# A change to a kernel

A Trainium2 kernel in raw Bass. Each change is traced through the code before it is run; then its result is given, and at the end why.

## The inputs

From the reference program:

~~~python
D_MODEL = 2048
BATCH = 1
SEQ = 256
DEPTH = 1
ATTN_HEADS = 8
ATTN_HEAD_DIM = 128
ATTN_WIDTH = ATTN_HEADS * ATTN_HEAD_DIM
DILATED_PATTERNS = ((128, 1), (512, 4), (2048, 16))
Q_BLOCK = 128
ROPE_THETA = 500000.0
ROT_DIM = ATTN_HEAD_DIM // 4
HGRN_HEADS = 8
HGRN_EXPAND = 128
HGRN_HEAD_V = 128
HGRN_KEY_WIDTH = HGRN_HEADS * HGRN_EXPAND
HGRN_VAL_WIDTH = HGRN_HEADS * HGRN_HEAD_V
HGRN_CHUNK = 64
MIX_WIDTH = ATTN_WIDTH + HGRN_VAL_WIDTH
IN_WIDTH = 3 * ATTN_WIDTH + 2 * HGRN_KEY_WIDTH + 2 * HGRN_VAL_WIDTH
D_FF = 5632
CONV_WIDTH = 3
N_MOD = 6
EPS = 1e-6
kernel_name = "hybrid_dilated_swa_hgrn2_convffn_adaln"
_drawn_inputs = setup_inputs
def setup_inputs(seed: int = 0) -> dict:
    key = jax.random.key(seed)
    ks = jax.random.split(key, 16)
    f32 = jnp.float32
    nrm = lambda k, shape, s: jax.random.normal(k, shape, f32) * s
    x = jax.random.normal(ks[0], (BATCH, SEQ, D_MODEL), f32)
    c = jax.random.normal(ks[1], (BATCH, D_MODEL), f32)
    offset = jax.random.randint(ks[2], (BATCH, 1), 0, 1024, dtype=jnp.int32)
    positions = offset + jnp.arange(SEQ, dtype=jnp.int32)[None, :]
    return {
        "x": x,
        "c": c,
        "positions": positions,
        "w_ada": nrm(ks[3], (DEPTH, D_MODEL, N_MOD * D_MODEL), 0.5 * D_MODEL ** -0.5),
        "b_ada": nrm(ks[4], (DEPTH, N_MOD * D_MODEL), 0.01),
        "norm1_w": 1.0 + nrm(ks[5], (DEPTH, D_MODEL), 0.02),
        "w_in": nrm(ks[6], (DEPTH, D_MODEL, IN_WIDTH), D_MODEL ** -0.5),
        "lb_logits": nrm(ks[7], (DEPTH + 1, HGRN_KEY_WIDTH), 0.5),
        "gnorm_w": 1.0 + nrm(ks[8], (DEPTH, HGRN_HEAD_V), 0.02),
        "w_out": nrm(ks[9], (DEPTH, MIX_WIDTH, D_MODEL), MIX_WIDTH ** -0.5),
        "norm2_w": 1.0 + nrm(ks[10], (DEPTH, D_MODEL), 0.02),
        "w_up": nrm(ks[11], (DEPTH, D_MODEL, 2 * D_FF), D_MODEL ** -0.5),
        "conv_w": nrm(ks[12], (DEPTH, CONV_WIDTH, 2 * D_FF), CONV_WIDTH ** -0.5),
        "conv_b": nrm(ks[13], (DEPTH, 2 * D_FF), 0.01),
        "w_down": nrm(ks[14], (DEPTH, D_FF, D_MODEL), D_FF ** -0.5),
        "final_norm_w": 1.0 + nrm(ks[15], (D_MODEL,), 0.02),
    }
def setup_inputs(seed=0):
    import zlib
    import numpy as np
    out = dict(_drawn_inputs(seed))
    spreads = {}
    factors = {'b_ada': 5.189,
     'norm1_w': 8.0,
     'lb_logits': 7.013,
     'gnorm_w': 8.0,
     'norm2_w': 8.0,
     'conv_b': 39.506,
     'final_norm_w': 7.547}
    for name, (base, spread) in spreads.items():
        noise = np.random.default_rng([zlib.crc32(name.encode()), seed]).standard_normal(out[name].shape)
        drawn = base * np.exp(spread * noise) if base else spread * noise
        out[name] = __import__('jax').numpy.asarray(drawn.astype(out[name].dtype))
    for name, factor in factors.items():
        out[name] = (out[name] * factor).astype(out[name].dtype)
    return out
~~~

## The kernel

This version passes the check below. Parts that the changes do not touch are left out, as marked.

~~~python
from contextlib import ExitStack
import numpy as np
import concourse.bass as bass
from concourse import mybir
F32 = mybir.dt.float32
F32R = mybir.dt.float32r
U8 = mybir.dt.uint8
I32 = mybir.dt.int32
ALU = mybir.AluOpType
ACT = mybir.ActivationFunctionType
AX = mybir.AxisListType
P = 128
SEQ, D, FF = 256, 2048, 5632
KT = D // P
TB = SEQ // P
HEADS, DH = 8, 128
# ... lines 17 to 20 left out
SCALE = DH ** -0.5
UW = 512
UK = 2
RING = 4
AHEAD = RING
AW = D // 2
# ... lines 27 to 35 left out
EARLY = 3
CHUNKS, CT = 4, 4
PER_CHUNK = 2 * EARLY
EARLY_UNITS = CHUNKS * PER_CHUNK
BANK = [(2, 0, 4)[n] if n < EARLY else n % 2 * 2 for n in range(NG)]
def unit_of(u):
    if u < EARLY_UNITS:
        return u % PER_CHUNK // 2, u // PER_CHUNK * 2 + u % 2
# ... lines 44 to 50 stand in the diff
HGRN_AT = [8 * (3 + hd) for hd in range(HEADS)]
ATT_AT = (72, 81, 90, 91, 98, 99, 106, 107)
ATT_S = (7, 7, 5, 7, 5, 7, 5, 7)
# ... lines 54 to 59 left out
def piece_steps():
    at = [EARLY_UNITS - 4 + k for k in range(4)]
# ... lines 62 to 65 left out
    for n in range(11, 14):
        at += [8 * n + k for k in (0, 1, 2, 3, 4, 5, 6)]
    return at + [OUT0 + k for k in range(25)]
# ... lines 69 to 75 stand in the diff
FINAL_DVE = ((0, slice(0, 768)), (0, slice(768, 1536)), (0, slice(1536, D)), (1, slice(1536, D)))
FINAL_ACT = ((1, slice(0, 768)), (1, slice(768, 1536)))
class Phase:
# ... lines 79 to 97 left out
class Steps:
    def __init__(self, eng, sem):
        self.eng, self.sem, self.n, self.base = eng, sem, 0, 0
    def do(self, ins):
        ins.then_inc(self.sem, 1)
        self.n += 1
    def wait(self, but=0):
        self.eng.wait_ge(self.sem, self.base + self.n - but)
    def then(self, ins):
        self.do(ins)
        self.wait()
# ... lines 109 to 113 left out
def constants():
    t, s = np.arange(P)[:, None], np.arange(P)[None, :]
    def mult(d):
# ... lines 117 to 125 left out
def build(nc, x, c, positions, w_ada, b_ada, norm1_w, w_in, lb_logits, gnorm_w, w_out,
          norm2_w, w_up, conv_w, conv_b, w_down, final_norm_w, tab_f32, tab_lv, out):
    w_in, w_out, w_up, w_down, w_ada = (w.rearrange("o k n -> (o k) n") for w in (w_in, w_out, w_up, w_down, w_ada))
    x_tok = x.rearrange("o (b p) d -> p (o b) d", p=P)
    out_tok = out.rearrange("o (b p) d -> p (o b) d", p=P)
    x1_dram = nc.dram_tensor("x1_spill", (P, TB, D), F32, kind="Internal").ap()
    with ExitStack() as ctx:
        def at(off, name, shape, dt=F32):
            return nc.alloc_sbuf_tensor_at(name, [P] + shape, dt, offset=BASE + off)
        def sem(name):
            return ctx.enter_context(nc.semaphore(name))
        BASE = 16512
        K = 1024
# ... lines 139 to 142 left out
        xT = at(16 * K, "xT", [KT, SEQ])
        h = at(64 * K, "h", [KT, 2, SEQ], F32R)
        xr = at(64 * K, "xr", [TB, D])
        g2b = at(80 * K, "g2b", [D])
        fnb = at(88 * K, "fnb", [D])
        Z = 96 * K
        pc = at(Z, "pc", [PC_RING, 2, CT * P])
# ... lines 150 to 156 stand in the diff
        proj = at(Z, "proj", [40, SEQ])
        gtok = at(Z + 16 * K, "gtok", [TB, HEADS * DH])
        vtok = at(Z + 40 * K, "vtok", [TB, 2 * HEADS * DH])
# ... lines 160 to 167 left out
        cosr = at(Z + 86 * K + 512, "cosr", [SEQ])
        sinr = at(Z + 87 * K + 512, "sinr", [SEQ])
# ... lines 170 to 193 left out
        Q = Z + 104 * K
        ident = at(Q, "ident", [P])
        ones = at(Q + 512, "ones", [P])
        evt = at(Z + 111 * K + 864 - 4 * K, "evt", [4, SEQ])
        lvl = at(Z + 111 * K + 864 - 4 * K, "lvl", [LEVELS, P])
        NPRM = 65 + 4 * 88
        prm = at(Q + K, "prm", [NPRM])
# ... lines 201 to 204 left out
        n1w, n2w, lbl = prm[:, 16:32], prm[:, 32:48], prm[:, 48:64]
        gn = prm[:, 64:65]
        cw, cb = prm[:, 65:65 + 264], prm[:, 65 + 264:65 + 352]
        csilu = small[:, 0:16]
        A1, B1, A2, B2 = (small[:, 16 + 16 * j:32 + 16 * j] for j in range(4))
        lb, one_lb, lbm = small[:, 80:88], small[:, 88:96], small[:, 96:104]
        lbe = small[:, 104:120]
        ss, rstd = small[:, 120:122], small[:, 122:124]
# ... lines 213 to 215 left out
        epsc = small[:, 130:131]
        epsq = small[:, 131:132]
        oss, ord_ = small[:, 138:154], small[:, 154:170]
        ssg = small[:, 170:178].rearrange("p (b g) -> p b g", b=TB)
        spare = small[:, 178:179]
        ssf = small[:, 179:187].rearrange("p (b g) -> p b g", b=TB)
        sparef = small[:, 187:188]
        b_shift, b_scale = small[:, 192:208], small[:, 208:224]
        gcol, acol = small[:, 224:240], small[:, 240:244]
        bank = ctx.enter_context(nc.psum_tensor("bank", [P, 8, 512], F32))
# ... lines 226 to 241 stand in the diff
        s_a = [sem(f"s_a{j}") for j in range(RING)]
        s_hi = sem("s_hi")
        s_lo = sem("s_lo")
# ... lines 245 to 252 left out
        s_redc = sem("s_redc")
# ... lines 254 to 259 left out
        s_prmT = sem("s_prmT")
        s_prm = sem("s_prm")
        s_csilu = sem("s_csilu")
        s_lbd = sem("s_lbd")
        s_lbe = sem("s_lbe")
        s_lb = sem("s_lb")
        s_ms = sem("s_ms")
        s_rt = sem("s_rt")
        s_xT = sem("s_xT")
        s_xTc = sem("s_xTc")
        s_ht = sem("s_ht")
        s_hhi = sem("s_hhi")
        s_h = sem("s_h")
        s_ang = sem("s_ang")
        s_cs = sem("s_cs")
# ... lines 275 to 298 left out
        s_row = sem("s_row")
# ... lines 300 to 341 left out
        def _(sp):
            def load_first(i):
                if i >= PC_RING:
                    if i - PC_RING in PC_OF_PE:
                        sp.wait_ge(s_pcp, PC_OF_PE.index(i - PC_RING) + 1)
                    else:
                        sp.wait_ge(s_pcd, PC_OF_DVE.index(i - PC_RING) + 1)
                ch, row = i // KT * CT * P, i % KT * P
                src = w_ada[row:row + P, 0:2 * D].rearrange("p (m n) -> p m n", m=2)[:, :, ch:ch + CT * P]
                sp.dma_start(pc[:, i % PC_RING], src).then_inc(s_pc[i % PC_RING], 16)
            def load(v, src):
                if v >= RING:
                    sp.wait_ge(s_lo, v - RING + 1)
                sp.dma_start(wraw[:, v % RING], src.rearrange("(k p) n -> p k n", p=P)).then_inc(s_w[v % RING], 16)
            def load_piece(p):
                mod, half = HALVES[p // 16]
                row = p % 16 * P
                if p < RING:
                    sp.wait_ge(s_h, KT)
                sp.wait_ge(s_ada, p + 1)
                sp.dma_start(araw[:, p % RING],
                             w_ada[row:row + P, mod * D + half * AW:mod * D + (half + 1) * AW]).then_inc(s_a[p % RING], 16)
            def load_in(v):
                n, j = unit_of(v)
# ... lines 366 to 384 stand in the diff
                    load_piece(p)
                    p += 1
                if v < PROJ_UNITS:
                    load_in(v)
# ... lines 389 to 391 left out
            def load_unit(w, unit, slot, k0, col):
                sp.wait_ge(s_lo, unit + (1 - RING))
                src = w[k0:k0 + UK * P, bass.ds(col, UW)].rearrange("(k p) n -> p k n", p=P)
                sp.dma_start(wraw[:, slot], src).then_inc(s_w[slot], 16)
            def load_ada(number, slot, mod, row, half):
                sp.wait_ge(s_ada, number + 1)
                src = w_ada[bass.ds(row, P), mod * D + half * AW:mod * D + (half + 1) * AW]
                sp.dma_start(araw[:, slot], src).then_inc(s_a[slot], 16)
# ... lines 400 to 421 left out
        def _(gp):
# ... lines 423 to 460 left out
            for s in range(UP0):
# ... lines 462 to 474 left out
                if s == 115:
                    gp.wait_ge(s_ao, HEADS)
                    gp.dma_start(x1[:], x_tok).then_inc(s_xre, 16)
                if s == SUM_AT[5] + 3:
                    gp.wait_ge(s_col, 6)
                    init_acc(acc_g2[:], G2, s_accg)
            gp.wait_ge(s_h, 2 * KT)
            gp.dma_start(x1_dram, x1[:]).then_inc(s_spill, 16)
            gp.wait_ge(s_spill, 16)
            gp.wait_ge(s_pe, DOWN.pe0)
            gp.dma_start(xr[:], x1_dram).then_inc(s_xr, 16)
            gp.dma_start(fnb[:], final_norm_w.rearrange("(o d) -> o d", o=1).to_broadcast([P, D])).then_inc(s_xr, 16)
# ... lines 487 to 501 stand in the diff
                    act.wait_ge(s_pe, ready)
# ... lines 503 to 550 stand in the diff
                for q in range(2):
                    src = ps[BANK[n] + q]
                    if name in ("hi", "av"):
                        col = (name == "av") * HEADS * DH + g * UW
                        act.activation(vtok[:, q, col:col + UW], src, ACT.Copy).then_inc(s_ev, 1)
                    elif name == "hg":
                        act.activation(gtok[:, q, g * UW:(g + 1) * UW], src, ACT.Silu).then_inc(s_ev, 1)
                    else:
                        first = SLOT[name] + 4 * g + 2 * q
                        func = {"hq": ACT.Silu, "hf": ACT.Sigmoid, "aq": ACT.Copy, "ak": ACT.Copy}[name]
                        act.activation(proj[:, first:first + 2, :], src.rearrange("p (a t) -> p a t", a=2), func).then_inc(s_ev, 1)
            def x1_squares(g, b):
# ... lines 563 to 565 left out
                act.activation(x1sq[:], x1[:, b, g * UW:(g + 1) * UW], ACT.Square, accum_out=ssg[:, b, g:g + 1]).then_inc(s_x1sq, 1)
            def x1_columns(g):
                for q in range(2):
                    act.wait_ge(s_x1T, 2 * g + q + 1)
                    act.activation(x1T[:, 4 * g + 2 * q:4 * g + 2 * q + 2, :],
                                   ps[4 + 2 * (g % 2) + q].rearrange("p (a t) -> p a t", a=2), ACT.Copy).then_inc(s_x1Tc, 1)
            def gate_diagonals(q):
# ... lines 573 to 575 left out
                for e in range(4):
                    act.activation(gdiag[:, e], ident[:], ACT.Copy, scale=gcol[:, 4 * q + e:4 * q + e + 1]).then_inc(s_gdiag, 1)
            for s in range(PER_CHUNK * (CHUNKS - 1), UP0):
                v = s + AHEAD
                if s < UP0 - 1:
                    hi_part(v % RING, (v // RING + 1) * 16, s + 1)
# ... lines 582 to 587 stand in the diff
                    if s == GATE_AT[q] + 1:
                        act.wait_ge(s_gate, q + 1)
                        if q == 0:
                            act.wait_ge(s_cross, HEADS)
                        act.activation(g1b[:, q * UW:(q + 1) * UW], ps[GATE_BANK[q]], ACT.Copy).then_inc(s_g1, 1)
                        if q < 3:
                            gate_diagonals(q + 1)
                for hd in range(HEADS):
                    s0 = HGRN_AT[hd]
                    if s == s0 - 1:
# ... lines 598 to 600 left out
                        else:
                            act.wait_ge(s_lb, 1)
                        sig = proj[:, HF + hd, :]
                        act.activation(decays(0), sig.rearrange("p (n c) -> p n c", c=2), ACT.Identity,
                                       bias=lb[:, hd:hd + 1], scale=one_lb[:, hd:hd + 1]).then_inc(s_tot, 1)
                    if s == s0:
# ... lines 607 to 609 left out
                        act.activation(ks[:, 0].rearrange("p (n c) -> p n c", c=2), decays(0), ACT.Identity,
                                       bias=ones[:, 0:1], scale=-1.0).then_inc(s_ks, 1)
                    elif s == s0 + 9:
                        act.wait_ge(s_mB, hd + 1)
                        for b in range(TB):
                            for r0, w, col in ((0, 32, 0), (64, 32, 0), (0, 64, 1)):
                                src = ps[5][r0:r0 + w, (2 * col + b) * P + r0 + w:(2 * col + b) * P + r0 + 2 * w]
                                act.activation(amat[r0:r0 + w, b * P + r0 + w:b * P + r0 + 2 * w], src, ACT.Copy).then_inc(s_mC, 1)
                        act.wait_ge(s_cross, hd + 1)
                        act.activation(amat[:, 2 * P:], ps[6][:, 0:P], ACT.Copy).then_inc(s_crossC, 1)
                    elif s == s0 + 11:
                        act.wait_ge(s_o, hd + 1)
                        st.wait()
                        for b in range(TB):
                            st.do(act.activation(osq[:, b], ps[6][:, b * P:(b + 1) * P], ACT.Square,
# ... lines 625 to 631 stand in the diff
                    buf, s0 = ATT_BUF[a], ATT_AT[a]
                    before = [e for e in range(a) if ATT_BUF[e] == buf]
                    if s == s0 + 2:
# ... lines 635 to 637 left out
                        act.activation(prob[buf][:, 0:P], smask[buf][:, 0:P], ACT.Exp, bias=mx[buf][:, 0:1],
                                       scale=SCALE, accum_out=den[buf][:, 0:1]).then_inc(s_prob, 1)
                        act.activation(prob[buf][:, P:], smask[buf][:, P:], ACT.Exp, bias=mx[buf][:, 1:2],
                                       scale=SCALE, accum_out=den[buf][:, 1:2]).then_inc(s_prob, 1)
                    elif s == s0 + 4:
                        act.wait_ge(s_rden, a + 1)
                        act.activation(prob[buf][:, 0:P], prob[buf][:, 0:P], ACT.Copy, scale=rden[buf][:, 0:1]).then_inc(s_pn, 1)
                        act.activation(prob[buf][:, P:], prob[buf][:, P:], ACT.Copy, scale=rden[buf][:, 1:2]).then_inc(s_pn, 1)
                    elif s == s0 + 6:
# ... lines 647 to 649 left out
                        act.activation(probT[buf][:], ps[ATT_S[a]][:, 0:3 * P], ACT.Copy).then_inc(s_pTc, 1)
                    elif s == s0 + 8:
                        act.wait_ge(s_ao, a + 1)
                        act.activation(mhi_a[:, a, :], ps[ATT_O[a]][:, 0:SEQ], ACT.Copy).then_inc(s_amh, 1)
                for half, at_, banks in ((0, 107, (0, 1)), (1, 115, (5, 7))):
                    if s == at_:
                        for q in range(2):
                            act.wait_ge(s_yT, 2 * half + q + 1)
                            act.activation(mhi_h[:, 4 * half + 2 * q:4 * half + 2 * q + 2, :],
                                           ps[banks[q]].rearrange("p (a t) -> p a t", a=2), ACT.Identity,
                                           scale=gn).then_inc(s_hmh, 1)
                for g in range(3):
# ... lines 662 to 668 stand in the diff
            x1_squares(3, 0)
            x1_squares(3, 1)
            act.wait_ge(s_ssum, 1)
            act.activation(rstd, ss, ACT.Sqrt, bias=epsc, scale=1.0 / D).then_inc(s_rt, 1)
# ... lines 673 to 675 left out
            for k in range(KT):
                act.wait_ge(s_ht, KT + k + 1)
                act.activation(h[:, k, 0, :], htmp[:, k % 2], ACT.Identity, bias=B2[:, k:k + 1]).then_inc(s_hhi, 1)
# ... lines 679 to 714 left out
            for g in range(ph.groups):
                for j in range(AHEAD, ph.units + AHEAD):
                    if g == 0 and j == AHEAD:
                        act.wait_ge(s_convg, 11)
                        act.activation(evt[:], bank[:, 4:8, 256:512], ACT.Copy).then_inc(s_evt, 1)
# ... lines 720 to 722 left out
                    if g == 0 and j == AHEAD + 5:
                        act.wait_ge(s_prod, 11)
                        act.activation(act_hi[:, NF - 4:, :], up[:], ACT.Copy).then_inc(s_acthi, 1)
                    if g and j == AHEAD + 2:
                        final_squares(g - 1)
                    if g == 3 and j == AHEAD + 4:
                        act.activation(sparef, epsc, ACT.Sqrt).then_inc(s_sprf, 1)
            final_squares(3)
            act.wait_ge(s_xsum, 1)
            act.activation(rstd, ss, ACT.Sqrt, bias=epsc, scale=1.0 / D).then_inc(s_rt, 1)
            act.wait_ge(s_rs, 1)
            for n, (b, cols) in enumerate(FINAL_ACT):
                act.activation(xr[:, b, cols], xr[:, b, cols], ACT.Copy, scale=ss[:, b:b + 1]).then_inc(s_fina, 1)
                act.wait_ge(s_fina, n + 1)
# ... lines 737 to 760 stand in the diff
                                     csilu[:, r:r + 1], start=(r == PE_TILES[c][0] and k == 0), stop=False,
                                     skip_group_check=True)
                last.then_inc(s_pcp, 1)
            def chunk_columns(c):
                pe.wait_ge(s_pcd, sum(i < (c + 1) * KT for i in PC_OF_DVE))
                for k in range(2 * CT):
                    last = pe.matmul(ps[6 + c % 2][:, k:k + 1], acc_c[:, c % 2, k * P:(k + 1) * P], ones[:, 0:1],
# ... lines 768 to 786 stand in the diff
            def channel_unit(n, j, slot):
                for f in range(4):
                    out = ps[BANK[n] + f // 2][:, f % 2 * SEQ:(f % 2 + 1) * SEQ]
                    cols = slice(f * P, (f + 1) * P)
                    for k in range(UK):
# ... lines 792 to 795 left out
                        last = pe.matmul(out, wlo[:, slot, k, cols], h[:, kk, 0, :], start=False, stop=(kk == KT - 1),
# ... lines 797 to 908 left out
            def gate_rows(q):
                pe.wait_ge(s_gdiag, 4 * q + 4)
                if q == 0:
                    pe.wait_ge(s_mB, HEADS)
                elif q == 1:
                    pe.wait_ge(s_oc, HEADS)
                else:
                    pe.wait_ge(s_amix, q + 1)
                pe.matmul(ps[GATE_BANK[q]], ones[:], gdiag[:].rearrange("p e t -> p (e t)"), start=True, stop=True).then_inc(s_gate, 1)
            def x1_transposes(g):
                if g < 2:
                    pe.wait_ge(s_amix, HEADS)
# ... lines 921 to 924 left out
                for b in range(TB):
                    pe.wait_ge(s_x1, 2 * g + b + 1)
                    for k in range(4):
                        col = k % 2 * SEQ + b * P
                        ins = pe.transpose(ps[4 + 2 * (g % 2) + k // 2][:, col:col + P],
                                           x1[:, b, (4 * g + k) * P:(4 * g + k + 1) * P], ident[:])
                        if b and k % 2:
# ... lines 932 to 938 stand in the diff
                        scores_a(hd)
                    elif s == HGRN_AT[hd] + 7:
                        scores_b(hd)
                    elif s == HGRN_AT[hd] + 10:
                        hgrn_out(hd)
                for a in range(HEADS):
# ... lines 945 to 958 left out
                elif s == 114:
                    pe.wait_ge(s_pTc, HEADS)
                    hgrn_transposes(1, (5, 7))
            for u in range(PROJ_UNITS):
# ... lines 963 to 966 left out
                if n < EARLY:
                    pe.wait_ge(s_h, UK * (j + 1))
                if GROUPS[n][0] in ("hi", "av", "hg"):
                    token_unit(BANK[n], j, u % RING, lambda kk, tok: h[:, kk, 0, tok], lambda kk, tok: h[:, kk, 1, tok], j * UK)
                else:
# ... lines 972 to 980 stand in the diff
                return (mhi_a if kk < HEADS else mhi_h)[:, kk % HEADS, tok]
            def mix_lo(kk, tok):
                return (mlo_a if kk < HEADS else mlo_h)[:, kk % HEADS, tok]
# ... lines 984 to 1059 left out
            for g in range(ph.groups):
                if g == 2:
                    pe.wait_ge(s_redc, 5)
                down_group(ph, g, lambda k, b: act_hi[:, k, b * P:(b + 1) * P], lambda k, b: act_lo[:, k, b * P:(b + 1) * P],
                           ph.unit0 + g * ph.units, (4, 6, 0, 2)[g], 2 if g == 0 else 6,
                           lambda j: 2 * KT + (UK * j) // 4 + 1)
        @block.vector
        def _(dve):
            st = Steps(dve, s_v)
# ... lines 1069 to 1087 stand in the diff
                T1 = 6.28125
                T2 = float(np.float32(np.round((2 * np.pi - T1) * 2 ** 20) / 2 ** 20))
                T3 = 2 * np.pi - T1 - T2
                dve.wait_ge(s_in, 7 * 16)
                st.then(dve.tensor_copy(wrap, posf.bitcast(I32)))
                st.then(dve.tensor_scalar(ang, wrap, freq, None, ALU.mult))
                st.then(dve.tensor_scalar(turns, ang, 1.0 / (2 * np.pi), MAGIC, ALU.mult, ALU.add))
                st.then(dve.tensor_scalar(turns, turns, -MAGIC, None, ALU.add))
                for part in (T1, T2, T3):
                    st.then(dve.scalar_tensor_tensor(out=ang, in0=turns, scalar=-part, in1=ang, op0=ALU.mult, op1=ALU.add))
                PI = float(np.float32(3.1415925))
                st.then(dve.tensor_scalar(ang, ang, PI, -PI, ALU.min, ALU.max))
                st.then(dve.tensor_scalar(turns, ang, np.pi / 2, None, ALU.add))
                st.then(dve.tensor_scalar(wrap, turns, PI, -2 * np.pi, ALU.is_gt, ALU.mult))
                st.then(dve.tensor_tensor(turns, turns, wrap, ALU.add))
                dve.tensor_scalar(turns, turns, PI, -PI, ALU.min, ALU.max).then_inc(s_ang, 1)
            def lo_part(unit, slot, ready):
                dve.wait_ge(s_hi, unit)
                dve.wait_ge(s_pe, ready)
                dve.tensor_tensor(wlo[:, slot], wraw[:, slot], whi[:, slot].bitcast(F32), ALU.subtract).then_inc(s_lo, 1)
            def first_piece(i):
                c, r = i // KT, i % KT
                dve.wait_ge(s_pc[i % PC_RING], (i // PC_RING + 1) * 16)
                a, new = acc_c[:, c % 2], pc[:, i % PC_RING].rearrange("p m n -> p (m n)")
                if r == 0:
                    if c >= 2:
                        dve.wait_ge(s_red, c - 1)
                    ins = dve.tensor_scalar(a, new, csilu[:, r:r + 1], None, ALU.mult)
                else:
                    dve.wait_ge(s_pcd, PC_OF_DVE.index(i))
                    ins = dve.scalar_tensor_tensor(out=a, in0=new, scalar=csilu[:, r:r + 1], in1=a, op0=ALU.mult, op1=ALU.add)
                ins.then_inc(s_pcd, 1)
            def chunk(c):
                cols, sums = slice(CT * c, CT * c + CT), ps[6 + c % 2]
                dve.wait_ge(s_red, c + 1)
# ... lines 1123 to 1139 stand in the diff
            dve.wait_ge(s_csilu, 1)
# ... lines 1141 to 1172 stand in the diff
                if r == 0:
                    dve.wait_ge(s_acch[hh % 2], 16 * (hh // 2 + 1))
                dve.wait_ge(s_a[p % RING], (p // RING + 1) * 16)
                dve.wait_ge(s_ada, p + 4)
                dve.scalar_tensor_tensor(out=a, in0=araw[:, p % RING], scalar=csilu[:, r:r + 1], in1=a,
                                         op0=ALU.mult, op1=ALU.add).then_inc(s_ada, 1)
            def second_norm(hh):
# ... lines 1180 to 1185 left out
                else:
                    dve.scalar_tensor_tensor(out=A2[:, cols], in0=col2[hh], scalar=1.0, in1=n2w[:, cols],
                                             op0=ALU.add, op1=ALU.mult).then_inc(s_colr, 1)
            def level(hd, l):
# ... lines 1190 to 1194 left out
                ins = dve.tensor_tensor(both(qk[:, l + 1]), both(qk[:, l]), factors(l).unsqueeze(2).to_broadcast([P, 4 * n, w]),
# ... lines 1196 to 1262 left out
            def out_columns(g):
                dve.wait_ge(s_xre, 16)
                dve.wait_ge(s_g1, g + 1)
                for b in range(TB):
# ... lines 1267 to 1273 left out
                    dve.tensor_tensor(ytmp[:], ps[g % 2 * 2 + b], g1b[:, cols], ALU.mult).then_inc(s_evac, 1)
                    dve.wait_ge(s_evac, 2 * g + b + 1 + 4)
                    dve.tensor_tensor(x1[:, b, cols], x1[:, b, cols], ytmp[:], ALU.add).then_inc(s_x1, 1)
            dve.wait_ge(s_lvm, 1)
            dve.wait_ge(s_cst, 5)
            for s in range(PER_CHUNK * (CHUNKS - 1), UP0):
# ... lines 1280 to 1285 left out
                for hd in range(HEADS):
                    if s == HGRN_AT[hd]:
                        first_level(hd)
                    elif s in (HGRN_AT[hd] + 1, HGRN_AT[hd] + 2, HGRN_AT[hd] + 3):
                        l = 2 * (s - HGRN_AT[hd])
                        level(hd, l - 1)
                        level(hd, l)
                    elif s == HGRN_AT[hd] + 5:
                        collect(hd, 0)
# ... lines 1295 to 1301 stand in the diff
                for a in range(HEADS):
                    if s == ATT_AT[a] + 1:
                        softmax_max(a)
# ... lines 1305 to 1319 left out
                for p in range(len(PIECE_AT)):
                    if s == PIECE_AT[p]:
                        piece(p)
                for g in range(3):
                    if s == OUT_AT[g]:
                        out_columns(g)
            out_columns(3)
            dve.wait_ge(s_x1sq, 8)
            dve.tensor_reduce(ss, ssg, AX.X, ALU.add).then_inc(s_ssum, 1)
            dve.wait_ge(s_rt, 2)
            st.then(dve.reciprocal(ss, rstd))
            for b in range(TB):
                dve.tensor_scalar(diag[:, b], ident[:], ss[:, b:b + 1], None, ALU.mult).then_inc(s_diag, 1)
            dve.wait_ge(s_row, 2)
            for k in range(KT + 1):
                if k < KT:
                    if k % 2 == 0:
                        dve.wait_ge(s_x1Tc, k // 2 + 1)
                    if k >= 2:
                        dve.wait_ge(s_h, KT + k - 1)
                    dve.scalar_tensor_tensor(out=htmp[:, k % 2], in0=x1T[:, k, :], scalar=A2[:, k:k + 1], in1=ps[4][:, 0:SEQ],
                                             op0=ALU.mult, op1=ALU.mult).then_inc(s_ht, 1)
                if k >= 1:
                    dve.wait_ge(s_hhi, KT + k)
                    dve.scalar_tensor_tensor(out=h[:, k - 1, 1, :], in0=htmp[:, (k - 1) % 2], scalar=B2[:, k - 1:k],
                                             in1=h[:, k - 1, 0, :].bitcast(F32), op0=ALU.add, op1=ALU.subtract).then_inc(s_h, 1)
# ... lines 1346 to 1351 left out
            def ada(a, mine, slot, count, row, half):
# ... lines 1353 to 1355 left out
                dve.scalar_tensor_tensor(out=a[:, cols], in0=araw[:, slot], scalar=csilu[:, bass.ds(row, 1)],
                                         in1=a[:, cols], op0=ALU.mult, op1=ALU.add).then_inc(s_ada, 1)
            ph = UP
            chan_groups = 0
            def conv_step(i, half, step):
# ... lines 1361 to 1376 left out
                elif step == 3:
                    st.wait()
                    for f in range(4):
                        ins = dve.scalar_tensor_tensor(out=dst[:, f, 2:], in0=evt[:, f, :SEQ - 2], scalar=w(0, f),
# ... lines 1381 to 1487 left out
~~~

## The check

Each version is built for the chip and then run in the instruction-level simulator with its race detector on. The run must end, and the outputs must be finite and agree with the reference within bounds. A version can fail by a data race, a semaphore race, a deadlock, NaN or inf, wrong values, a read of memory that it has not written, or a refusal by the build. The simulator fills memory that was never written with NaN and refuses most reads of bytes that still belong to an earlier tile. The race detector takes semaphore waits and drains, with what follows from them, as order. Queue order serves between TensorE's matmuls and transposes, except in the row-tile case below; on another engine it does not order a compute instruction's write after an earlier compute instruction's read, whatever the distance. It also counts as data races, when nothing orders them, two engines on one PSUM bank and 32-partition quadrant, reads included; two matmuls from different row tiles of one tiling mode into one bank and quadrant; and two Pool instructions in which different Q7 cores both read or both write the same 16 partitions, the cores being counted from each operand's start partition. A wait on an engine's compute instruction covers its earlier compute instructions. Most reads of SBUF or PSUM bytes last written under another tensor's name are refused, padding included.

## Change 1, to the kernel above

~~~diff
--- before.py
+++ after.py
@@ -44,7 +44,7 @@
     return u // 8, u % 8
 EVAC_AT = [EARLY_UNITS - PER_CHUNK + 2 * n + 1 if n < EARLY else 8 * n + 7 for n in range(NG)]
 PC_RING = 12
-PE_TILES = ((1, 4, 7, 10, 13), (3, 7, 11), (3, 7, 11), (3, 7, 11))
+PE_TILES = ((2, 5, 8, 11), (1, 5, 9, 13), (1, 5, 9, 13), (1, 5, 9, 13))
 PC_OF_PE = [c * KT + r for c in range(CHUNKS) for r in PE_TILES[c]]
 PC_OF_DVE = [i for i in range(CHUNKS * KT) if i not in PC_OF_PE]
 OUT0, UP0 = PROJ_UNITS, PROJ_UNITS + 32
@@ -69,7 +69,7 @@
 PIECE_AT = piece_steps()
 assert len(PIECE_AT) == 96
 OUT_AT = (OUT0 + 8, OUT0 + 16, OUT0 + 24)
-SUM_AT = (PIECE_AT[15] + 3, PIECE_AT[31] + 3, 95, 108, 126, 140)
+SUM_AT = (PIECE_AT[15] + 3, PIECE_AT[31] + 3, 95, 108, 127, 140)
 SUM_BANK = (7, 7, 6, 6, 4, 7)
 GATE_AT = (90, 92, 100, 102)
 GATE_BANK = (4, 6, 4, 6)
@@ -150,7 +150,6 @@
         junk = at(Z + 48 * K, "junk", [D])
         x0 = at(Z + 56 * K, "x0", [TB, D])
         rows = at(Z + 73 * K + 512, "rows", [5, P])
-        rrow = at(Z + 84 * K + 768, "rrow", [SEQ])
         diag0 = at(Z + 88 * K + 512, "diag0", [TB, P])
         acc_c = at(Z + 94 * K, "acc_c", [2, 2 * CT * P])
         htmp0 = at(Z + 102 * K, "htmp0", [2, SEQ])
@@ -226,16 +225,16 @@
         ps = [bank[:, b, :] for b in range(8)]
         col2 = [ps[SUM_BANK[hh]][:, 400 + 8 * hh:408 + 8 * hh] for hh in range(6)]
         s_in = sem("s_in")
+        s_c = sem("s_c")
         s_inc = sem("s_inc")
         s_cst = sem("s_cst")
         s_lvm = sem("s_lvm")
-        s_x = sem("s_x")
+        s_x = [sem("s_xa"), sem("s_xb")]
         s_xre = sem("s_xre")
         s_w = [sem(f"s_w{j}") for j in range(RING)]
         s_pc = [sem(f"s_pc{j}") for j in range(PC_RING)]
         s_pcp = sem("s_pcp")
         s_pcd = sem("s_pcd")
-        s_rrow = sem("s_rrow")
         s_diag0 = sem("s_diag0")
         s_gdiag = sem("s_gdiag")
         s_gate = sem("s_gate")
@@ -366,19 +365,23 @@
                 name, g = GROUPS[n]
                 col = COLUMN[name] + g * UW
                 load(v, w_in[j * UK * P:(j + 1) * UK * P, col:col + UW])
+            sp.dma_start(rows[0:16, 0, :], c.rearrange("o (r p) -> (o r) p", p=P)).then_inc(s_c, 16)
+            sp.dma_start(ident[:], tab_f32[:, 0:P]).then_inc(s_c, 16)
+            for b in range(TB):
+                sp.dma_start(x0[:, b], x_tok[:, b]).then_inc(s_x[b], 16)
             for r in range(KT):
                 load_first(r)
                 if r in (11, 13):
                     load_in((r - 11) // 2)
             load_in(2)
             load_in(3)
-            for c in range(CHUNKS - 1):
+            for n in range(CHUNKS - 1):
                 for r in range(KT):
-                    load_first((c + 1) * KT + r)
+                    load_first((n + 1) * KT + r)
                     if r % 4 == 3:
-                        load_in(PER_CHUNK * c + RING + r // 4)
-                load_in(PER_CHUNK * c + RING + 4)
-                load_in(PER_CHUNK * c + RING + 5)
+                        load_in(PER_CHUNK * n + RING + r // 4)
+                load_in(PER_CHUNK * n + RING + 4)
+                load_in(PER_CHUNK * n + RING + 5)
             p = 0
             for v in range(PER_CHUNK * (CHUNKS - 1) + RING, UP0):
                 while p < len(PIECE_AT) and PIECE_AT[p] + 5 <= v:
@@ -487,15 +490,13 @@
         @block.scalar
         def _(act):
             st = Steps(act, s_s)
-            r0 = 0
-            for src in (c.rearrange("o (r p) -> (o r) p", p=P), norm1_w.rearrange("o (r p) -> (o r) p", p=P),
+            r0 = 16
+            for src in (norm1_w.rearrange("o (r p) -> (o r) p", p=P),
                         norm2_w.rearrange("o (r p) -> (o r) p", p=P), lb_logits.rearrange("o (r p) -> (o r) p", p=P),
                         gnorm_w, b_ada[:, 0:2 * D].rearrange("o (r p) -> (o r) p", p=P)):
                 n = src.shape[0]
                 act.dma_start(rows[r0:r0 + n, 0, :], src).then_inc(s_inc, 16)
                 r0 += n
-            act.dma_start(ident[:], tab_f32[:, 0:P]).then_inc(s_inc, 16)
-            act.dma_start(x0[:], x_tok).then_inc(s_x, 16)
             def hi_part(slot, count, ready=None):
                 act.wait_ge(s_w[slot], count)
                 if ready is not None:
@@ -503,48 +504,39 @@
                 act.activation(whi[:, slot], wraw[:, slot], ACT.Copy).then_inc(s_hi, 1)
             def hi_ahead(ph, unit0, i, j, pe0, loads):
                 hi_part((unit0 + j) % RING, i * loads + ((unit0 + j) // RING + 1) * 16, slot_free(ph, pe0, j))
-            act.wait_ge(s_prm, 1)
-            act.activation(csilu, prm[:, 0:16], ACT.Silu).then_inc(s_csilu, 1)
-            act.wait_ge(s_lbd, 1)
-            act.activation(lbe, lbe, ACT.Exp).then_inc(s_lbe, 1)
-            def norm_sums(src, squares):
-                for b in range(TB):
-                    if b:
-                        st.wait()
-                    st.do(act.activation(squares[:], src[:, b, :], ACT.Square, accum_out=ss[:, b:b + 1]))
-                st.wait()
-                act.activation(rstd, ss, ACT.Sqrt, bias=epsc, scale=1.0 / D).then_inc(s_rt, 1)
-            act.wait_ge(s_x, 16)
+            act.wait_ge(s_prmT, 1)
+            act.activation(csilu, ps[0][:, 0:16], ACT.Silu).then_inc(s_csilu, 1)
             act.wait_ge(s_cst, 5)
-            norm_sums(x0, junk)
+            for b in range(TB):
+                act.wait_ge(s_x[b], 16)
+                if b:
+                    st.wait()
+                st.do(act.activation(junk[:], x0[:, b, :], ACT.Square, accum_out=ss[:, b:b + 1]))
+            st.wait()
+            act.activation(rstd, ss, ACT.Sqrt, bias=epsc, scale=1.0 / D).then_inc(s_rt, 1)
             for k in range(KT // 2):
                 act.wait_ge(s_xT, k + 1)
                 act.activation(xT[:, 2 * k:2 * k + 2, :], ps[2 + k % 4][:, :].rearrange("p (a t) -> p a t", a=2),
                                ACT.Copy).then_inc(s_xTc, 1)
-            act.wait_ge(s_row, 1)
-            act.activation(rrow[:], ps[7][:, 0:SEQ], ACT.Copy).then_inc(s_rrow, 1)
             def first_hi(v):
                 hi_part(v % RING, (v // RING + 1) * 16, v - RING + 1 if v >= RING else None)
-            def chunk_hi(c):
-                for k in range(CT * c, CT * c + CT):
-                    act.wait_ge(s_ht, k + 1)
-                    act.activation(h[:, k, 0, :], htmp0[:, k % 2], ACT.Identity, bias=B1[:, k:k + 1]).then_inc(s_hhi, 1)
+            def chunk_hi(n):
+                act.wait_ge(s_redc, n + 1)
+                for k in range(CT * n, CT * n + CT):
+                    if k >= 2:
+                        act.wait_ge(s_h, k - 1)
+                    act.activation(htmp0[:, k % 2], xT[:, k, :], ACT.Identity, bias=B1[:, k:k + 1], scale=A1[:, k:k + 1]).then_inc(s_ht, 1)
+                    act.activation(h[:, k, 0, :], xT[:, k, :], ACT.Identity, bias=B1[:, k:k + 1], scale=A1[:, k:k + 1]).then_inc(s_hhi, 1)
             first_hi(0)
             first_hi(1)
             chunk_hi(0)
-            first_hi(2)
-            first_hi(3)
-            for n in range(CHUNKS - 1):
-                u0 = PER_CHUNK * n + RING
-                for j in range(4):
-                    first_hi(u0 + j)
-                chunk_hi(n + 1)
-                first_hi(u0 + 4)
-                first_hi(u0 + 5)
-                if n == 1:
-                    act.wait_ge(s_ang, 1)
-                    act.activation(sinr[:], sinr[:], ACT.Sin).then_inc(s_cs, 1)
-                    act.activation(cosr[:], cosr[:], ACT.Sin).then_inc(s_cs, 1)
+            for v in range(2, PER_CHUNK * (CHUNKS - 1) + RING):
+                first_hi(v)
+                if v % PER_CHUNK == 1:
+                    chunk_hi(v // PER_CHUNK)
+                if v == 2 * PER_CHUNK + 1:
+                    act.wait_ge(s_lbd, 1)
+                    act.activation(lbe, lbe, ACT.Exp).then_inc(s_lbe, 1)
             def evacuate(n):
                 name, g = GROUPS[n]
                 act.wait_ge(s_pe, EVAC_AT[n] + 1)
@@ -582,6 +574,10 @@
                 for n in range(NG):
                     if s == EVAC_AT[n]:
                         evacuate(n)
+                if s == EARLY_UNITS + 2:
+                    act.wait_ge(s_ang, 1)
+                    act.activation(sinr[:], sinr[:], ACT.Sin).then_inc(s_cs, 1)
+                    act.activation(cosr[:], cosr[:], ACT.Sin).then_inc(s_cs, 1)
                 if s == GATE_AT[0] - 1:
                     gate_diagonals(0)
                 for q in range(4):
@@ -625,7 +621,7 @@
                                                  accum_out=oss[:, 2 * hd + b:2 * hd + b + 1]))
                         act.wait_ge(s_scA, hd + 1)
                         act.activation(proj[:, HQ + hd, :], ps[6][:, 0:SEQ], ACT.Copy).then_inc(s_oc, 1)
-                if s == HGRN_AT[HEADS - 1] + 13:
+                if s == HGRN_AT[HEADS - 1] + 17:
                     st.wait()
                     act.activation(ord_, oss, ACT.Sqrt, bias=epsq, scale=1.0 / DH).then_inc(s_ort, 1)
                 for a in range(HEADS):
@@ -662,7 +658,7 @@
                     if s == OUT_AT[g] + 1:
                         x1_squares(g, 0)
                         x1_squares(g, 1)
-                    elif s == OUT_AT[g] + 4:
+                    elif s == OUT_AT[g] + 5:
                         x1_columns(g)
                 if s == UP0 - 3:
                     act.activation(spare, epsc, ACT.Sqrt).then_inc(s_spre, 1)
@@ -737,24 +733,15 @@
                 act.dma_start(out_tok[:, b, cols], xr[:, b, cols]).then_inc(s_out, 16)
         @block.tensor
         def _(pe):
-            pe.wait_ge(s_inc, 7 * 16)
-            pe.transpose(ps[0][:, 0:97], rows[0:97, 0, :], ident[0:97, 0:97]).then_inc(s_prmT, 1)
-            pe.wait_ge(s_x, 16)
-            for k in range(KT // 2):
-                if k >= 4:
-                    pe.wait_ge(s_xTc, k - 3)
-                for a in range(2):
-                    for b in range(TB):
-                        last = pe.transpose(ps[2 + k % 4][:, a * SEQ + b * P:a * SEQ + (b + 1) * P],
-                                            x0[:, b, (2 * k + a) * P:(2 * k + a + 1) * P], ident[:])
-                last.then_inc(s_xT, 1)
+            pe.wait_ge(s_c, 2 * 16)
+            pe.transpose(ps[0][:, 0:16], rows[0:16, 0, :], ident[0:16, 0:16]).then_inc(s_prmT, 1)
+            pe.wait_ge(s_inc, 5 * 16)
+            pe.transpose(ps[1][:, 0:97], rows[0:97, 0, :], ident[0:97, 0:97]).then_inc(s_prmT, 1)
             def first_piece(i):
                 c, r = i // KT, i % KT
                 pe.wait_ge(s_pc[i % PC_RING], (i // PC_RING + 1) * 16)
                 if r == PE_TILES[c][0]:
-                    if c == 1:
-                        pe.wait_ge(s_rrow, 1)
-                    elif c:
+                    if c >= 2:
                         pe.wait_ge(s_redc, c - 1)
                 for k in range(2 * CT):
                     last = pe.matmul(ps[6 + c % 2][:, k:k + 1], pc[:, i % PC_RING, k // CT, k % CT * P:(k % CT + 1) * P],
@@ -768,19 +755,25 @@
                                      start=False, stop=True, skip_group_check=True)
                 last.then_inc(s_red, 1)
             pe.wait_ge(s_csilu, 1)
-            for r in PE_TILES[0]:
-                first_piece(r)
-                if r == 4:
+            first_piece(2)
+            for k in range(KT // 2):
+                if k >= 4:
+                    pe.wait_ge(s_xTc, k - 3)
+                for a in range(2):
                     for b in range(TB):
-                        pe.wait_ge(s_diag0, b + 1)
-                        last = pe.matmul(ps[7][:, b * P:(b + 1) * P], ones[:], diag0[:, b], start=True, stop=True)
-                    last.then_inc(s_row, 1)
-                elif r == 7:
-                    pe.wait_ge(s_in, 7 * 16)
-                    pe.wait_ge(s_prm, 2)
-                    for t in range(4):
-                        last = pe.transpose(ps[0][:, 97 + 88 * t:97 + 88 * (t + 1)], rows[0:88, 1 + t, :], ident[0:88, 0:88])
-                    last.then_inc(s_prmT, 1)
+                        if k == 0 and a == 0:
+                            pe.wait_ge(s_diag0, b + 1)
+                        last = pe.matmul(ps[2 + k % 4][:, a * SEQ + b * P:a * SEQ + (b + 1) * P],
+                                         x0[:, b, (2 * k + a) * P:(2 * k + a + 1) * P], diag0[:, b], start=True, stop=True)
+                last.then_inc(s_xT, 1)
+            first_piece(5)
+            first_piece(8)
+            pe.wait_ge(s_in, 7 * 16)
+            pe.wait_ge(s_prm, 2)
+            for t in range(4):
+                last = pe.transpose(ps[1][:, 97 + 88 * t:97 + 88 * (t + 1)], rows[0:88, 1 + t, :], ident[0:88, 0:88])
+            last.then_inc(s_prmT, 1)
+            first_piece(11)
             chunk_columns(0)
             pe.wait_ge(s_xTc, KT // 2)
             pe.wait_ge(s_prm, 3)
@@ -932,7 +925,7 @@
                             ins.then_inc(s_x1T, 1)
             def after(s):
                 for g in range(3):
-                    if s == OUT_AT[g] + 2:
+                    if s == OUT_AT[g] + 3:
                         x1_transposes(g)
                 for hd in range(HEADS):
                     if s == HGRN_AT[hd] + 3:
@@ -972,9 +965,9 @@
                     channel_unit(n, j, u % RING)
                 if u < EARLY_UNITS - PER_CHUNK:
                     c, t = u // PER_CHUNK + 1, u % PER_CHUNK
-                    if t < 3:
+                    if t < 4:
                         first_piece(c * KT + PE_TILES[c][t])
-                    elif t == 3:
+                    if t == 3:
                         chunk_columns(c)
                 after(u)
             def mix_hi(kk, tok):
@@ -1069,19 +1062,23 @@
             dve.sem_inc(s_convu, 1)
             dve.sem_inc(s_ada, RING)
             dve.sem_inc(s_evac, 4)
-            dve.wait_ge(s_prmT, 1)
-            dve.tensor_copy(prm[:, 0:65], ps[0][:, 0:65]).then_inc(s_prm, 1)
-            st.do(dve.tensor_copy(b_shift, ps[0][:, 65:81]))
-            dve.tensor_scalar(b_scale, ps[0][:, 81:97], 1.0, None, ALU.add).then_inc(s_prm, 1)
-            dve.wait_ge(s_prm, 1)
-            st.then(dve.tensor_tensor(lbm, lbl[:, 0:8], lbl[:, 8:16], ALU.max))
-            st.do(dve.tensor_tensor(lbe[:, 0:8], lbl[:, 0:8], lbm, ALU.subtract))
-            dve.tensor_tensor(lbe[:, 8:16], lbl[:, 8:16], lbm, ALU.subtract).then_inc(s_lbd, 1)
-            dve.wait_ge(s_lbe, 1)
-            st.then(dve.tensor_tensor(lbm, lbe[:, 0:8], lbe[:, 8:16], ALU.add))
-            st.then(dve.reciprocal(lbm, lbm))
-            st.then(dve.tensor_tensor(lb, lbe[:, 0:8], lbm, ALU.mult))
-            dve.tensor_scalar(one_lb, lb, -1.0, 1.0, ALU.mult, ALU.add).then_inc(s_lb, 1)
+            def parameters():
+                dve.wait_ge(s_prmT, 2)
+                st.do(dve.tensor_copy(prm[:, 0:65], ps[1][:, 0:65]))
+                st.do(dve.tensor_copy(b_shift, ps[1][:, 65:81]))
+                dve.tensor_scalar(b_scale, ps[1][:, 81:97], 1.0, None, ALU.add).then_inc(s_prm, 2)
+                dve.wait_ge(s_prm, 2)
+                st.wait()
+            def bound_logits():
+                st.then(dve.tensor_tensor(lbm, lbl[:, 0:8], lbl[:, 8:16], ALU.max))
+                st.do(dve.tensor_tensor(lbe[:, 0:8], lbl[:, 0:8], lbm, ALU.subtract))
+                dve.tensor_tensor(lbe[:, 8:16], lbl[:, 8:16], lbm, ALU.subtract).then_inc(s_lbd, 1)
+            def bound():
+                dve.wait_ge(s_lbe, 1)
+                st.then(dve.tensor_tensor(lbm, lbe[:, 0:8], lbe[:, 8:16], ALU.add))
+                st.then(dve.reciprocal(lbm, lbm))
+                st.then(dve.tensor_tensor(lb, lbe[:, 0:8], lbm, ALU.mult))
+                dve.tensor_scalar(one_lb, lb, -1.0, 1.0, ALU.mult, ALU.add).then_inc(s_lb, 1)
             def angles():
                 posf, ang, turns, wrap = rtmp[:, 0, :], sinr[:], cosr[:], rtmp[:, 1, :]
                 MAGIC = 1.5 * 2 ** 23
@@ -1123,17 +1120,10 @@
                 st.do(dve.tensor_tensor(B1[:, cols], sums[:, 0:CT], b_shift[:, cols], ALU.add))
                 st.then(dve.tensor_tensor(acol, sums[:, CT:2 * CT], b_scale[:, cols], ALU.add))
                 dve.tensor_tensor(A1[:, cols], acol, n1w[:, cols], ALU.mult).then_inc(s_redc, 1)
-                dve.wait_ge(s_redc, c + 1)
-                for k in range(CT * c, CT * c + CT + 1):
-                    if k < CT * c + CT:
-                        if k >= 2:
-                            dve.wait_ge(s_h, k - 1)
-                        dve.scalar_tensor_tensor(out=htmp0[:, k % 2], in0=xT[:, k, :], scalar=A1[:, k:k + 1], in1=rrow[:],
-                                                 op0=ALU.mult, op1=ALU.mult).then_inc(s_ht, 1)
-                    if k > CT * c:
-                        dve.wait_ge(s_hhi, k)
-                        dve.scalar_tensor_tensor(out=h[:, k - 1, 1, :], in0=htmp0[:, (k - 1) % 2], scalar=B1[:, k - 1:k],
-                                                 in1=h[:, k - 1, 0, :].bitcast(F32), op0=ALU.add, op1=ALU.subtract).then_inc(s_h, 1)
+                for k in range(CT * c, CT * c + CT):
+                    dve.wait_ge(s_ht, k + 1)
+                    dve.wait_ge(s_hhi, k + 1)
+                    dve.tensor_tensor(h[:, k, 1, :], htmp0[:, k % 2], h[:, k, 0, :].bitcast(F32), ALU.subtract).then_inc(s_h, 1)
             def first_lo(v):
                 dve.wait_ge(s_hi, v + 1)
                 dve.tensor_tensor(wlo[:, v], wraw[:, v], whi[:, v].bitcast(F32), ALU.subtract).then_inc(s_lo, 1)
@@ -1141,32 +1131,39 @@
             for r in range(KT):
                 if r not in PE_TILES[0]:
                     first_piece(r)
-                if r == 3:
+                if r == 1:
+                    parameters()
+                elif r == 3:
                     dve.wait_ge(s_rt, 1)
                     st.then(dve.reciprocal(ss, rstd))
                     for b in range(TB):
                         dve.tensor_scalar(diag0[:, b], ident[:], ss[:, b:b + 1], None, ALU.mult).then_inc(s_diag0, 1)
-                elif r == 8:
-                    angles()
-                    dve.wait_ge(s_prmT, 2)
-                    dve.tensor_copy(prm[:, 65:], ps[0][:, 97:97 + NPRM - 65]).then_inc(s_prm, 1)
+                elif r == 13:
+                    dve.wait_ge(s_prmT, 3)
+                    dve.tensor_copy(prm[:, 65:], ps[1][:, 97:97 + NPRM - 65]).then_inc(s_prm, 1)
                 elif r in (14, 15):
                     first_lo(r - 14)
             dve.wait_ge(s_xTc, KT // 2)
-            dve.wait_ge(s_rrow, 1)
             chunk(0)
-            first_lo(2)
-            first_lo(3)
             for c in range(CHUNKS - 1):
-                v = PER_CHUNK * c + RING
+                v = PER_CHUNK * c
                 for r in range(KT):
                     if r not in PE_TILES[c + 1]:
                         first_piece((c + 1) * KT + r)
-                    if r % 4 == 3:
-                        lo_part(v + r // 4 + 1, (v + r // 4) % RING, v + r // 4 - RING + 1)
+                    if r in (2, 4, 8, 11, 15):
+                        e = (2, 4, 8, 11, 15).index(r) + 2
+                        if v + e < RING:
+                            first_lo(v + e)
+                        else:
+                            lo_part(v + e + 1, (v + e) % RING, v + e - RING + 1)
+                lo_part(v + 8, (v + 7) % RING, v + 7 - RING + 1)
+                if c == 1:
+                    bound_logits()
+                elif c == 2:
+                    bound()
                 chunk(c + 1)
-                for e in (4, 5):
-                    lo_part(v + e + 1, (v + e) % RING, v + e - RING + 1)
+            for v in range(PER_CHUNK * (CHUNKS - 1) + 2, PER_CHUNK * (CHUNKS - 1) + RING):
+                lo_part(v + 1, v % RING, v - RING + 1)
             def piece(p):
                 hh, r = p // 16, p % 16
                 a = acc[:, hh % 2 * AW:(hh % 2 + 1) * AW]
@@ -1295,7 +1292,9 @@
                 for r in range(4):
                     if s == ROPES[r] + 2:
                         turn(r)
-                if s == HGRN_AT[HEADS - 1] + 14:
+                if s == EARLY_UNITS - 3:
+                    angles()
+                if s == HGRN_AT[HEADS - 1] + 18:
                     dve.wait_ge(s_oc, HEADS)
                     dve.wait_ge(s_ort, 1)
                     st.then(dve.reciprocal(ord_, ord_))
~~~

### Trace

1. Hunks in order.
 - PE_TILES: chunk 0 (2,5,8,11), the others (1,5,9,13); changes PC_OF_PE and PC_OF_DVE.
 - SUM_AT[4] goes from 126 to 127. `rrow` and `s_rrow` go; `s_c` is new; `s_x` becomes a pair.
 - SP: loads c, ident and x0 halves first; loop variable `c` becomes `n`.
 - ACT: r0 = 16, five small loads; csilu from ps[0]; squares per half; `chunk_hi` writes htmp0 and h hi from xT; `lbe` Exp and Sin move later; ord_ Sqrt at +17; x1_columns at +5.
 - PE: prm transposes go to ps[1]; x0 is transposed by matmul against diag0; four tiles per later chunk; x1_transposes at +3.
 - DVE: `parameters`, `bound_logits`, `bound`; lo half by subtraction; lo_part order; angles at EARLY_UNITS-3; +18.

2. Names in SP. `c` is the kernel argument. The old SP body held `for c in range(CHUNKS - 1)`, which would make `c` local to the function; the new loop uses `n`, so `c.rearrange` resolves to the argument. `load_first` has its own `ch`. In ACT, `c` is no longer read, and `chunk_hi(n)` uses n. Closed.

3. Small loads. rows[0:16] come from SP on s_c; norm1 16:32, norm2 32:48, lb 48:64, gnorm 64, b_ada 65:97: five transfers, s_inc 80 = `5 * 16`. PE waits s_c 32, which both transfers must complete, then transposes rows[0:16] to ps[0][:,0:16]. The second transpose reads rows[0:97] after s_inc 80. s_c has two DMAs on one semaphore, but the wait is for the full total. Closed. Other s_c or s_inc users in omitted lines cannot be seen.

4. s_prmT: 1, 2, then 3. ACT waits 1 and reads ps[0] for csilu. Can PE be writing bank 0 then? The second transpose goes to bank 1. The next bank 0 writer is projection unit 0, BANK[0]=2, BANK[1]=0 for n=1. unit_of: u 0..5 gives n=0,0,1,1,2,2, so unit 2 writes banks 0 and 1. By then PE has waited s_csilu and the DVE copy signalled by s_prm 3 (`pe.wait_ge(s_prm, 3)`). Bank 1: DVE reads ps[1] in `parameters` after s_prmT 2. The third batch writes bank 1 after `pe.wait_ge(s_prm, 2)`. DVE's increment is `then_inc(s_prm, 2)` on the last reader, which covers earlier ones. Then `prm[:, 65:]` is copied at r==13 after s_prmT 3, giving s_prm 3. Closed.

5. csilu no longer waits on prm. Does any later reader want `prm[:, 0:16]`? prm[0:65] is still copied whole from ps[1]. Closed. lbl is read in `bound_logits`, after `st.wait()` in `parameters`. n1w is read in chunk(); same wait. b_shift and b_scale: s_prm 2 covers b_scale and st.wait covers b_shift.

6. Norm and diag0. ACT: s_cst 5, s_x[b] 16, squares into ss, Sqrt to rstd, s_rt 1. DVE at r==3: waits s_rt 1, reciprocal, diag0 twice; ident was loaded by SP, s_c 32 seen by PE, then s_prmT, so ordered transitively. DVE holds s_csilu, after s_prmT 1. PE matmul with x0 as stationary and diag0 moving: out[m, n] = sum_p x0[p, m] diag0[p, n] = x0[n, m] * ss[n]: a scaled transpose. Two-factor normalisation then A1 scale + B1 in ACT. Values agree.
 x0 readiness for PE: `s_diag0` follows s_rt, which follows both s_x waits. Precision: x0 and diag0 are F32 tiles (at default F32), so fp32 matmul. Closed. ones is no longer read there.

7. Deadlock in the early stretch. PE: first_piece(2) needs s_pc and csilu; then diag0. DVE: first_piece(0), (1), `parameters` (s_prmT 2, issued before csilu wait), then r=3, s_rt. PC ring 12: load_first(12) waits on consumption of piece 0 by DVE; piece 14 waits on s_pcp 1, done by PE first. Piece 17 needs piece 5. SP order: load_in(0) after r=11, load_in(1) after r=13. PE's x0 loop needs s_xTc from ACT; ACT reaches that after Sqrt, waiting s_prmT 1, s_cst and s_x, then s_xT for each copy. Then PE first_piece(5), (8), waits s_in and s_prm 2, first_piece(11). DVE r==13 waits s_prmT 3; PE gets there after x0. No cycle: DVE r=12 load needs DVE piece 0, r=13 needs piece 1. r=14 loads after PE piece 2. Closed.
 first_lo(0) at r=14 needs s_hi 1; ACT first_hi(0) follows xT copies. Fine.

8. Banks 2..5 with the scaled transposes: ps[2+k%4]; k>=4 waits s_xTc k-3. Projection unit 0 writes bank 2 after `s_xTc, KT // 2`. Closed. Bank 6 holds chunk 0 sums (PE) and 7 chunk 1. The old `c == 1` wait guarded the row in ps[7], now unused. Who else uses ps[7] early? Nothing printed. Chunks 2 and 3 wait s_redc c-1. Closed.

9. Accumulation in bank 6: first piece start at r == PE_TILES[c][0] and k == 0; r=2 is first for chunk 0, r=1 for others. chunk_columns adds with start=False and stop=True. The intervening matmuls hit other banks. Closed.

10. chunk_columns(c) timing: now for t==3, first_piece then chunk_columns. Four tiles t=0..3 with c=1..3, all issued by u=6(c-1)+3. chunk_columns waits for DVE count of pieces in chunks ≤ c: 12 each. DVE in chunk-c loop interleaves lo_part with v+e, e = 2..6 at r=2,4,8,11,15. For c=0: v=0; e=2,3 first_lo; e=4: lo_part(5, 0, 1) waits s_hi 5 and s_pe 1. PE unit 0 requires s_h 2 from chunk(0), done before. e=5: s_pe 2; e=6 at r=15: lo_part(7, 2, 3) waits s_pe 3, that is units 0,1,2 done. PE unit 3 then chunk_columns(1), needing DVE piece 15 of chunk 1, issued before lo e=6 at r=15. PE unit 2 needs lo 3 and s_h 2, available. PE first_piece at t=2, r=9, needs load. Then lo_part(8, 3, 4) waits s_pe 4: unit 3 is done before chunk_columns(1). s_pe is incremented by the unit itself. Then chunk(1) waits s_red 2. Fine.

11. ACT against this. Loop v=2..: first_hi(v) for v≥4 waits s_pe v-3; chunk_hi(1) at v=7: 7%6==1. first_hi(7) waits s_w and s_pe 4. chunk_hi(1) waits s_redc 2, from DVE after lo 7. The lo 7 needs s_hi 8, given by first_hi(7) before chunk_hi. Good. Loop end: 6*3+4=22, so v to 21; chunk_hi at 7, 13, 19: chunks 1,2,3. DVE for c=2: v=12, e to 18, then 19, chunk(3), then 20, 21. Matches. Main loop starts at s=18 with hi_part v=22. Good.
 c=1: v=6, e=2..6 gives 8..12, then 13. c=0 covered 2..7. Continuous.
 SP load order: n=0: load_in 4,5,6,7 within, then 8,9. lo 6 at r=15 needs hi 6, load of unit 6 emitted after r=11; `load(6)` waits s_lo 3 = RING offset 6-4+1=3, done at e=2. load 7 waits s_lo 4 after r=15; SP order load_first(31) precedes load_in(7). load_in(4) after r=3 needs s_lo 1; load_in(5) needs s_lo 2; load_in(6) needs lo 3, i.e. e=2, done at DVE r=2. Fine. load_in(8) waits s_lo 5 at DVE r=8, fine; load_in(9) s_lo 6. For n=1, load_first(32..) slots need consumption of chunk-1 pieces 20..., including PE pieces 21, 25, 29. PE 29 is at unit 3, not blocked by SP later. Fine.

12. lbe: DVE `bound_logits` at c==1 after lo 13, before chunk(2). ACT waits s_lbd at v==13, after chunk_hi(2), which needs s_redc 3. DVE signals s_lbd before chunk(2). ACT's Exp gives s_lbe; DVE `bound` at c==2. No cycle. lbm, lbe writes are disjoint from acol.

13. chunk_hi: htmp0[k%2] written after s_h k-1, i.e. k-2's subtract done; DVE waits s_ht and s_hhi k+1, subtracts, s_h k+1. Later code has s_ht KT+k+1, s_hhi KT+k, s_h 2*KT: totals 16 each from the first norm. Consistent. ACT reads xT it wrote itself; is that covered by a semaphore? `act.wait_ge(s_redc, n+1)` comes after chunk_columns(0), and PE waits s_xTc 8 only after chunk_columns(0) in its order. But DVE waits `s_xTc, KT // 2` before chunk(0) and then raises s_redc, so the order reaches ACT. A1, B1 follow s_redc; B1 is followed by the st.then of acol. Closed.

14. angles moved to s == EARLY_UNITS-3 = 21. It uses rtmp, sinr, cosr. sinr at Z+86.5K to 87.5K, cosr to 88.5K; rtmp's place is left out. Sines are awaited on s_ang at ACT s=26, after DVE s=21, so no cycle: before s_ang DVE at 21 waits only s_in, st and its lo parts. sinr spans Z+86.5K to 88.5K with cosr; rows ends at Z+76K, x0 at Z+72K, diag0 starts at Z+88.5K: no overlap among printed names. The rope consumers' waits are left out; `s_cs` itself is unchanged at 2. Whether a tile loaded or evacuated by step 21 shares rtmp's bytes cannot be read from the printed lines.

15. Late shifts. ord_ Sqrt at ACT 97, DVE at 98: producer precedes. x1 for OUT_AT 120/128/136: DVE out_columns, PE transposes 123/131/139, ACT columns 125/133/141. SUM at 127 in bank 4 follows ACT's step 125, the same distance of two as before; g=2 returns to banks 4 and 5 at 139. Bank-4 guards of the sum are left out. ACT at 125 needs s_pe 126 at most for its hi part, and PE unit 127 uses slots prepared earlier, so no cycle.

16. Forecast. Every printed semaphore chain closes: counts of s_prm, s_prmT, s_ht, s_hhi and s_h match their consumers. The riskiest new access is ACT reading its own xT in `chunk_hi`, closed by `dve.wait_ge(s_xTc, KT // 2)` ahead of s_redc. The residue is the later life of rtmp before `angles`. A pass is forecast.

Verdict before the run: it passes the check (chance of passing: 72 in 100).

### Result

The version deadlocked.

~~~text
DeadlockException: Deadlock detected!
simulate(): machine quiescent with 15 timeline(s) still parked — deadlock:
  The program has branches, so an instruction said to be still to come may never run.
  Core 0: DVE is stuck at I-9781 (EventSemaphore, just before kernel.py:1339): s_row (Sem190) is 1 and must be >= 2. Everything found on this core that adds to it ha
~~~

## Trying a fix

The message, cut after its first entry, parks DVE at s_row, whose value is 1 where at least 2 is needed. The printed wait is `dve.wait_ge(s_row, 2)`, after the `diag` products of the second norm. Before the change PE raised s_row twice: once with the row product of `diag0` into ps[7] in the first norm, and, likely in a left-out line, once with the row that this wait needs. The change drops the first increment along with `rrow`, since x0 is now multiplied by `diag0` directly, but leaves the later count at 2. Only one increment remains, so DVE waits for ever. A repair can make the wait count the second norm's row as the first increment. Lowering it to 1 does so; another producer would restore a product that the change set out to remove. The other printed waits shared by both norms, on s_rt, s_ht, s_hhi and s_h, keep their first-norm increments.

~~~diff
--- before.py
+++ after.py
@@ -1330,5 +1330,5 @@
             for b in range(TB):
                 dve.tensor_scalar(diag[:, b], ident[:], ss[:, b:b + 1], None, ALU.mult).then_inc(s_diag, 1)
-            dve.wait_ge(s_row, 2)
+            dve.wait_ge(s_row, 1)
             for k in range(KT + 1):
                 if k < KT:
~~~

With the first norm's increment gone, value 1 can only come from the row product of the second norm, so the wait still orders DVE's read of ps[4] after that matmul and can now end. The run had already come as far as the second norm. What remains open is a left-out reader of s_row with an old count, the place of `rtmp`, and any race or wrong value that the deadlock hid. A pass is likely. Chance of passing: 84 in 100.

The patched version passed the check.

The run confirms that threshold 1 is reached, and the check found no second fault behind the deadlock; the patched version was not run on a chip. The patch cures the fault and gives up nothing. The place of the second row product, and its order before DVE's read of ps[4], rest on left-out lines. "another producer would restore a product" is false: a bare `dve.sem_inc(s_row, 1)` beside `dve.sem_inc(s_convu, 1)` would also mend the count.

## Why change 1 failed

The rule comes from the code and the message: a cumulative semaphore's threshold must not exceed the increments still issued. Before the change, PE's `last.then_inc(s_row, 1)` after the two `diag0` products supplied the part of the total that the first norm owed. A chip would hang too: the Trainium skill's page on hangs lists an unsatisfiable semaphore wait as a cause.

The trace in hindsight. No step visited `s_row`. Step 1 records "`rrow` and `s_rrow` go", but not the removed `last.then_inc(s_row, 1)`. Step 8 saw that the row in `ps[7]` was "now unused" and looked only at the bank, not at the semaphore signalled with it. Step 13 did the needed count for `s_ht`, `s_hhi` and `s_h`. Step 16 then claimed that "Every printed semaphore chain closes", which assumed this one. The unchanged wait in DVE's second norm, printed in the kernel, beside two deleted lines naming `s_row`, would have shown the shortfall.

Other slips: step 14 swaps two tiles. The printed lines put `cosr` at `Z + 86 * K + 512` and `sinr` at `Z + 87 * K + 512`; the joint span that the step uses is right. Step 4 first calls projection unit 0 the next writer of bank 0, but with BANK[0]=2 that unit writes bank 2; the step's own next sentence rightly gives unit 2.

To carry over. When a change removes a block that increments a semaphore used again later, list every remaining wait on that semaphore and recount its threshold against the increments that are left.
